# A change to a kernel

A Trainium2 kernel in raw Bass. Each change is traced through the code before it is run; then its result is given, and at the end why.

## The inputs

From the reference program:

~~~python
D_MODEL = 1024
BATCH = 1
SEQ = 512
DEPTH = 1
N_HEADS = 8
HEAD_DIM = 64
ATTN_WIDTH = N_HEADS * HEAD_DIM
MOBA_BLOCK = 256
MOBA_TOPK = 3
Q_CHUNK = 32
SGU_CHUNK = 128
SGU_GROUPS = 8
SGU_WIDTH = D_MODEL // 2
SGU_GROUP_DIM = SGU_WIDTH // SGU_GROUPS
N_BRANCHES = 2
IN_WIDTH = 3 * ATTN_WIDTH + 2 * SGU_WIDTH + N_BRANCHES * D_MODEL
N_EXPERTS = 32
EXPERT_TOPK = 4
D_EXPERT = D_MODEL
SWIGLU_LIMIT = 7.0
SWIGLU_ALPHA = 1.702
ROW_BLOCK = 128
NORM_EPS = 1e-5
kernel_name = "hybrid_moba_gmlp_moe_layer"
_drawn_inputs = setup_inputs
def setup_inputs(seed: int = 0) -> dict:
    key = jax.random.key(seed)
    ks = jax.random.split(key, 20)
    f32 = jnp.float32
    nrm = lambda k, shape, fan_in: jax.random.normal(k, shape, f32) * (fan_in ** -0.5)
    L = DEPTH
    return {
        "x": jax.random.normal(ks[0], (BATCH, SEQ, D_MODEL), f32),
        "mix_norm_g": 1.0 + 0.05 * jax.random.normal(ks[1], (L, D_MODEL), f32),
        "w_in": nrm(ks[2], (L, D_MODEL, IN_WIDTH), D_MODEL),
        "w_attn_out": nrm(ks[3], (L, ATTN_WIDTH, D_MODEL), ATTN_WIDTH),
        "sgu_ln_g": 1.0 + 0.05 * jax.random.normal(ks[4], (L, SGU_WIDTH), f32),
        "sgu_ln_b": 0.01 * jax.random.normal(ks[5], (L, SGU_WIDTH), f32),
        "w_spatial": nrm(ks[6], (L, SGU_GROUPS, SGU_CHUNK, SGU_CHUNK), SGU_CHUNK),
        "b_spatial": 1.0 + 0.01 * jax.random.normal(ks[7], (L, SGU_GROUPS, SGU_CHUNK), f32),
        "w_sgu_out": nrm(ks[8], (L, SGU_WIDTH, D_MODEL), SGU_WIDTH),
        "w_mix_out": nrm(ks[9], (L, D_MODEL, D_MODEL), D_MODEL),
        "ffn_norm_g": 1.0 + 0.05 * jax.random.normal(ks[10], (L, D_MODEL), f32),
        "w_router": nrm(ks[11], (L, D_MODEL, N_EXPERTS), D_MODEL),
        "b_router": 0.01 * jax.random.normal(ks[12], (L, N_EXPERTS), f32),
        "w_gate_up": nrm(ks[13], (L, N_EXPERTS, D_MODEL, 2 * D_EXPERT), D_MODEL),
        "b_gate_up": 0.01 * jax.random.normal(ks[14], (L, N_EXPERTS, 2 * D_EXPERT), f32),
        "w_down": nrm(ks[15], (L, N_EXPERTS, D_EXPERT, D_MODEL), D_EXPERT),
        "b_down": 0.01 * jax.random.normal(ks[16], (L, N_EXPERTS, D_MODEL), f32),
        "final_norm_g": 1.0 + 0.05 * jax.random.normal(ks[17], (D_MODEL,), f32),
    }
def setup_inputs(seed=0):
    import zlib
    import numpy as np
    out = dict(_drawn_inputs(seed))
    spreads = {}
    factors = {'sgu_ln_b': 3.551, 'b_spatial': 3.743, 'b_gate_up': 8.0, 'b_down': 8.0}
    for name, (base, spread) in spreads.items():
        noise = np.random.default_rng([zlib.crc32(name.encode()), seed]).standard_normal(out[name].shape)
        drawn = base * np.exp(spread * noise) if base else spread * noise
        out[name] = jnp.asarray(drawn.astype(out[name].dtype))
    for name, factor in factors.items():
        out[name] = (out[name] * factor).astype(out[name].dtype)
    return out
~~~

## The kernel

This version passes the check below. Parts that the changes do not touch are left out, as marked.

~~~python
from contextlib import ExitStack
import concourse.bass as bass
from concourse import mybir
F32 = mybir.dt.float32
F32R = mybir.dt.float32r
BF16 = mybir.dt.bfloat16
I32 = mybir.dt.int32
U32 = mybir.dt.uint32
ALU = mybir.AluOpType
ACT = mybir.ActivationFunctionType
AX_X = mybir.AxisListType.X
P = 128
D = 1024
KD = D // P
SEQ = 512
TT = SEQ // P
HEADS, HD = 8, 64
ATTN_W = HEADS * HD
SGU_W = D // 2
GROUPS = 8
E = 32
TOPK = 4
EPS = 1e-5
LIMIT, ALPHA = 7.0, 1.702
FAR = -1.0e30
SKIP = 65536.0
PIECE = 2048
N_IN = (3 * ATTN_W + 2 * SGU_W + 2 * D) // 256
N_MIX = N_IN + 2 + 2 + D // 256
RAW_A, SPLIT_A = 3, 2
RAW_B, SPLIT_B = 6, 4
EARLY = RAW_B + 2
PER_E = 12
GU_P = 8
MAX_OVER = (SEQ * TOPK) // (P + 1)
BLOCKS = 48
IDENT, DIST, ROUTE_CONSTS, LATE_CONSTS = 2, 4, 11, 18
CONSTS = 16 * (3 + GROUPS + 1)
assert E + MAX_OVER < BLOCKS and PER_E % RAW_B == 0 and PER_E % SPLIT_B == 0
def build(nc, x, mix_norm_g, w_in, w_attn_out, sgu_ln_g, sgu_ln_b, w_spatial, b_spatial, w_sgu_out, w_mix_out,
          ffn_norm_g, w_router, b_router, w_gate_up, b_gate_up, w_down, b_down, final_norm_g, out):
    ctx = ExitStack()
    with ctx:
        base = -(-nc.sbuf_base // 64) * 64
        count = [0]
        def at(offset, shape, dt, name):
            count[0] += 1
            return nc.alloc_sbuf_tensor_at(name, shape, dt, offset=base + offset)
        K = 1024
        raw = [at(8 * K * s, [P, PIECE], F32, f"raw{s}") for s in range(RAW_A)]
        whi = [at(24 * K + 8 * K * s, [P, PIECE], F32R, f"whi{s}") for s in range(SPLIT_A)]
        wlo = [at(40 * K + 8 * K * s, [P, PIECE], F32R, f"wlo{s}") for s in range(SPLIT_A)]
        h2 = at(56 * K, [P, TT, D], F32, "h2")
        qT = at(56 * K, [P, HEADS // 2, SEQ], F32, "qT")
        kT = at(64 * K, [P, HEADS // 2, SEQ], F32, "kT")
        S0 = 72 * K
        small_at = [S0]
        def small(shape, dt, name):
            n = 1
            for v in shape[1:]:
                n *= v
            size = -(-n * (2 if dt == BF16 else 4) // 64) * 64
            t = at(small_at[0], shape, dt, name)
            small_at[0] += size
            return t
        ident = small([P, P], F32, "ident")
        gcol = small([P, KD], F32, "gcol")
        fcol = small([P, KD], F32, "fcol")
        stat = small([P, 4, 8], F32, "stat")
        bn = small([P, TT, 6], F32, "bn")
        mv = small([P, TT, 2], F32, "mv")
        negmax = small([P, 2, 4], F32, "negmax")
        rowsum = small([P, 2, 4], F32, "rowsum")
        rinv = small([P, 2, 4], F32, "rinv")
        top8 = small([P, TT, 8], F32, "top8")
        idx8 = small([P, TT, 8], U32, "idx8")
        topw = small([P, TT, TOPK], F32, "topw")
        wsum = small([P, TT], F32, "wsum")
        xidx = small([P, BLOCKS], I32, "xidx")
        yidx = small([P, BLOCKS], I32, "yidx")
        expert_of = small([P, BLOCKS], I32, "expert_of")
        n_blocks = small([P, 1], I32, "n_blocks")
        cur_x = small([P, 1], I32, "cur_x")
        cur_y = small([P, 1], I32, "cur_y")
        late = small([P, 16], F32, "late")
        wlate = small([P, TT], F32, "wlate")
        xlast = small([P, 1], F32, "xlast")
        brow = small([P, E], F32, "brow")
        assert small_at[0] <= 76 * K, small_at[0]
        A0 = 76 * K
        xnh = at(A0, [P, KD, SEQ], F32R, "xnh")
        xnl = at(A0 + 16 * K, [P, KD, SEQ], F32R, "xnl")
        gates = at(A0 + 32 * K, [P, 2 * KD, SEQ], F32, "gates")
        x_in = at(A0 + 32 * K, [P, TT, D], F32, "x_in")
        xn = at(A0 + 48 * K, [P, TT, D], F32, "xn")
        v = at(A0 + 64 * K, [P, TT, ATTN_W], F32, "v")
        sgh = at(A0 + 64 * K, [P, 4, SEQ], F32R, "sgh")
        prob = at(A0 + 72 * K, [P, 1280], F32, "prob")
        probT = at(A0 + 77 * K, [P, 1280], F32, "probT")
        sgl = at(A0 + 72 * K, [P, 4, SEQ], F32R, "sgl")
        u = at(A0 + 82 * K, [P, 4, SEQ], F32, "u")
        vv = at(A0 + 90 * K, [P, TT, SGU_W], F32, "vv")
        wsp = at(A0 + 90 * K, [P, GROUPS, P], F32, "wsp")
        ah = at(A0 + 98 * K, [P, HEADS // 2, SEQ], F32R, "ah")
        al = at(A0 + 106 * K, [P, HEADS // 2, SEQ], F32R, "al")
        wspT = at(A0 + 114 * K, [P, GROUPS, P], F32, "wspT")
        dist = at(A0 + 118 * K, [P, SEQ], F32, "dist")
        lng = at(A0 + 120 * K, [P, SGU_W], F32, "lng")
        lnb = at(A0 + 122 * K, [P, SGU_W], F32, "lnb")
        bsp = at(A0 + 124 * K, [P, 4, P], F32, "bsp")
        assert 76 + 126 <= 207
        R0 = A0 + 64 * K
        hn = at(R0, [P, TT, D], F32, "hn")
        hT = at(R0 + 16 * K, [P, KD, SEQ], F32, "hT")
        wr = at(R0 + 32 * K, [P, KD, E], F32, "wr")
        frow = at(A0 + 60 * K, [P, D], F32, "frow")
        rt_at = [0]
        def region(offset):
            rt_at[0] = offset
        def rt(shape, dt, name):
            n = 1
            for w in shape[1:]:
                n *= w
            t = at(rt_at[0], shape, dt, name)
            rt_at[0] += -(-n * (2 if dt == BF16 else 4) // 64) * 64
            return t
        region(R0 + 33 * K)
        iota_e = rt([P, 48], F32, "iota_e")
        iota_s = rt([P, P], F32, "iota_s")
        pcol = rt([P, 1], F32, "pcol")
        kcol = rt([P, 16], F32, "kcol")
        before = rt([P, P], BF16, "before")
# ... lines 133 to 151 left out
        hot_v = rt([P, 16, 96], BF16, "hot_v")
        row = rt([P, 48], F32, "row")
        rnk = rt([P, 48], F32, "rnk")
        skp = rt([P, 48], F32, "skp")
        exf = rt([P, 16], F32, "exf")
# ... lines 157 to 164 left out
        seld = at(A0 + 56 * K + 512, [2 * E, P], F32R, "seld")
        selt = at(A0 + 57 * K, [2 * E, BLOCKS], F32, "selt")
        xgat = at(A0 + 60 * K, [P, D], F32, "xgat")
        B0 = A0 + 64 * K
# ... lines 169 to 183 left out
        ps = ctx.enter_context(nc.psum_tensor("ps", [P, 8, 512], F32))
        hn_dram = nc.dram_tensor("hn_dram", (SEQ, D), F32).ap()
        y_dram = nc.dram_tensor("y_dram", (SEQ * TOPK, D), F32).ap()
        def sem(name):
            return ctx.enter_context(nc.semaphore(name))
# ... lines 189 to 197 left out
        pool_made = sem("pool_made")
        dve_step = sem("dve_step")
# ... lines 200 to 216 left out
        xidx_ready, tables_ready = sem("xidx_ready"), sem("tables_ready")
        exps_in, exps_out = sem("exps_in"), sem("exps_out")
        bias_made = sem("bias_made")
        idx_copied, idx_seen, x_landed, y_stored = sem("idx_copied"), sem("idx_seen"), sem("x_landed"), sem("y_stored")
        selh_made, seld_made = sem("selh_made"), sem("seld_made")
        x_turned, xth_made, xtl_made = sem("x_turned"), sem("xth_made"), sem("xtl_made")
        gu_done, gate_made, up_made, sig_made, gu_mult, hid_made = (
            sem("gu_done"), sem("gate_made"), sem("up_made"), sem("sig_made"), sem("gu_mult"), sem("hid_made"))
# ... lines 225 to 240 left out
        def piece_source(n):
            if n < N_IN:
                return win[n], 8
            if n < N_IN + 2:
                return wao[n - N_IN], 4
            if n < N_IN + 4:
                return wso[n - N_IN - 2], 4
            return wmo[n - N_IN - 4], 8
        def mix_slot(n):
            k = piece_source(n)[1]
            return (whi[n % SPLIT_A][:].rearrange("p (k c) -> p k c", k=k),
                    wlo[n % SPLIT_A][:].rearrange("p (k c) -> p k c", k=k))
# ... lines 253 to 257 left out
        def y_load(i):
            return 2 * (i // 4) + i % 2, i // 2 % 2
        def y_slot(i):
            return (i + 4) % RAW_B
        def wait_task(eng, task):
            if ends_piece[task]:
                eng.wait_ge(piece_used, task_piece[task] + 1)
            else:
                eng.wait_ge(task_done, sum(not x for x in ends_piece[:task + 1]))
# ... lines 267 to 275 left out
        def _(sp):
            def expert_source(e, j):
                if j < GU_P:
                    return w_gate_up[0][e, j * P:(j + 1) * P, :]
                return w_down[0][e, (j - GU_P) * 256:(j - GU_P + 1) * 256, :].rearrange("(p two) c -> p (two c)", two=2)
# ... lines 281 to 314 left out
            def load(turn, j, expert):
                sp.wait_ge(low_made, (turn - 1) * PER_E + (M0 + GU_P + j - RAW_B + 1))
                sp.dma_start(raw_b[j % RAW_B][:], expert_source(expert, j % PER_E)).then_inc(raw_landed[j % RAW_B], 16)
# ... lines 318 to 329 left out
            for i in range(4):
                sp.wait_ge(low_made, nb * PER_E + (M0 + GU_P + i - PER_E - RAW_B + 1))
                sp.dma_start(raw_b[i][:], expert_source(last, GU_P + i)).then_inc(raw_landed[i], 16)
            sp.wait_ge(y_stored, nb * 16)
            for i in range(2 * TT):
                t, half = y_load(i)
# ... lines 336 to 345 left out
            sp.wait_ge(out_stored, 16 * TT)
        @block.gpsimd
        def _(pool):
            made = [0]
            def step(ins, wait=True):
                made[0] += 1
                ins.then_inc(pool_made, 1)
                if wait:
                    pool.wait_ge(pool_made, made[0])
            step(nc.gpsimd.memset(ident[:], 0.0))
            step(nc.gpsimd.affine_select(out=ident[:], in_=ident[:], compare_op=ALU.not_equal, fill=1.0, base=0,
                                         pattern=[[-1, P]], channel_multiplier=1))
            step(nc.gpsimd.iota(dist[:], pattern=[[1, SEQ]], base=-(SEQ - P), channel_multiplier=-1,
                                allow_small_or_imprecise_dtypes=True))
            step(nc.gpsimd.affine_select(out=dist[:], in_=dist[:], compare_op=ALU.is_ge, fill=FAR, base=SEQ - P,
                                         pattern=[[-1, SEQ]], channel_multiplier=1))
            pool.wait_ge(wspT_made, 2)
            nc.gpsimd.affine_select(out=wspT[:], in_=wspT[:], compare_op=ALU.is_ge, fill=0.0, base=0,
                                    pattern=[[0, GROUPS], [1, P]], channel_multiplier=-1).then_inc(wsp_masked, 1)
            pool.wait_ge(piece_used, N_IN + 4)
            pool.dma_start(wr[:], w_router[0].rearrange("(k p) e -> p k e", p=P)).then_inc(wr_loaded, 16)
            for half in range(2):
                pool.dma_start(biasr[half * E:(half + 1) * E, 0:2 * D], b_gate_up[0]).then_inc(bias_loaded, 16)
                pool.dma_start(biasr[half * E:(half + 1) * E, 2 * D:3 * D], b_down[0]).then_inc(bias_loaded, 16)
            step(nc.gpsimd.iota(iota_e[:], pattern=[[1, 48]], base=0, channel_multiplier=0,
                                allow_small_or_imprecise_dtypes=True))
            step(nc.gpsimd.iota(iota_s[:], pattern=[[1, P]], base=0, channel_multiplier=0,
                                allow_small_or_imprecise_dtypes=True))
            step(nc.gpsimd.iota(pcol[:], pattern=[[1, 1]], base=0, channel_multiplier=1,
                                allow_small_or_imprecise_dtypes=True))
            step(nc.gpsimd.iota(kcol[:], pattern=[[1, TT], [TT, TOPK]], base=1, channel_multiplier=0,
                                allow_small_or_imprecise_dtypes=True))
            step(nc.gpsimd.memset(onesb[:], 1.0))
            step(nc.gpsimd.memset(ones_e[:], 1.0))
            step(nc.gpsimd.affine_select(out=before[:], in_=onesb[:], compare_op=ALU.is_gt, fill=0.0, base=0,
                                         pattern=[[1, P]], channel_multiplier=-1))
            pool.wait_ge(ml_made, KD)
            pool.dma_start(frow[:], ffn_norm_g[0].rearrange("(o c) -> o c", o=1).broadcast_to((P, D))).then_inc(frow_loaded, 16)
            step(nc.gpsimd.memset(selt[:], 0.0))
            step(nc.gpsimd.affine_select(out=selt[:], in_=selt[:], compare_op=ALU.not_equal, fill=1.0, base=0,
                                         pattern=[[-1, BLOCKS]], channel_multiplier=1))
            step(nc.gpsimd.affine_select(out=selt[:], in_=selt[:], compare_op=ALU.not_equal, fill=1.0, base=-E,
                                         pattern=[[-1, BLOCKS]], channel_multiplier=1))
            last_token = nc.gpsimd.to_reg(SEQ - 1)
            last_row = nc.gpsimd.to_reg(SEQ * TOPK - 1)
            def gather(b, copies):
                nc.gpsimd.tensor_copy(cur_x[:], xidx[:, bass.ds(b, 1)]).then_inc(idx_copied, 1)
                pool.wait_ge(idx_copied, copies)
                pool.sem_inc(idx_seen, 1)
                pool.indirect_dma_start(out=xgat[:], out_offset=None, in_=hn_dram,
                                        in_offset=bass.IndirectOffsetOnAxis(ap=cur_x[:, 0:1].bitcast(U32), axis=0),
                                        bounds_check=last_token, oob_is_err=False).then_inc(x_landed, 16)
            def scatter(b, copies):
                nc.gpsimd.tensor_copy(cur_y[:], yidx[:, bass.ds(b, 1)]).then_inc(idx_copied, 1)
                pool.wait_ge(idx_copied, copies)
                pool.sem_inc(idx_seen, 1)
                pool.indirect_dma_start(out=y_dram, out_offset=bass.IndirectOffsetOnAxis(ap=cur_y[:, 0:1].bitcast(U32), axis=0),
                                        in_=yb[:], in_offset=None,
                                        bounds_check=last_row, oob_is_err=False).then_inc(y_stored, 16)
            def select(dst, e, signal):
                nc.gpsimd.tensor_copy(dst[:], selt[:, bass.ds(e, 1)].broadcast_to((2 * E, P))).then_inc(signal, 1)
            select(selh, 0, selh_made)
            select(seld, 0, seld_made)
            for t in range(TT):
                pool.wait_ge(hn_made, t + 1)
                pool.dma_start(hn_d[t], hn[:, t, :]).then_inc(hn_stored, 16)
            step(nc.gpsimd.memset(xgat[:], 0.0))
            pool.wait_ge(low_made, M0 + 1)
            for m in (1, 2):
                pool.wait_ge(high_made, M0 + m + 1)
                nc.gpsimd.tensor_tensor(wlo_b[m][:], raw_b[m][:], whi_b[m][:].bitcast(F32), ALU.subtract).then_inc(low_made, 1)
            pool.wait_ge(xidx_ready, 1)
            pool.wait_ge(hn_stored, 16 * TT)
            gather(0, 1)
            pool.wait_ge(x_turned, 1)
            gather(1, 2)
            pool.wait_ge(tables_ready, 1)
            nb = pool.value_load(n_blocks[0:1, 0:1], min_val=E, max_val=E + MAX_OVER)
            step(nc.gpsimd.memset(yb[:], 0.0))
            scatter(nb - 1, 3)
            pool.wait_ge(gu_done, 1)
            select(selh, 1, selh_made)
            pool.dma_start(gfin[:], final_norm_g.rearrange("(o c) -> o c", o=1).broadcast_to((P, D))).then_inc(bias_loaded, 16)
            nc.gpsimd.tensor_copy(xlast[:], xidx[:, bass.ds(nb - 1, 1)]).then_inc(pool_made, 1)
            nc.gpsimd.iota(iota_t[:], pattern=[[1, SEQ]], base=0, channel_multiplier=0,
                           allow_small_or_imprecise_dtypes=True).then_inc(pool_made, 1)
            with pool.Fori(1, nb) as e:
                now = pool.value_load(expert_of[0:1, bass.ds(e, 1)], min_val=0, max_val=E - 1)
                after = pool.value_load(expert_of[0:1, bass.ds(e + 1, 1)], min_val=0, max_val=E - 1)
                pool.wait_ge(x_turned, e + 1)
                pool.wait_ge(x_landed, e * 16 + 16)
                gather(e + 1, e * 2 + 2)
                pool.wait_ge(gu_done, e + 1)
                select(selh, after, selh_made)
                pool.wait_ge(y_made, e)
                scatter(e - 1, e * 2 + 3)
                select(seld, now, seld_made)
                pool.wait_ge(y_stored, e * 16 + 16)
            pool.wait_ge(x_landed, nb * 16 + 16)
        @block.scalar
        def _(act):
            def mix_high(n):
                act.wait_ge(raw_landed[n % RAW_A], 16 * (n // RAW_A + 1))
                if n >= SPLIT_A:
                    act.wait_ge(piece_used, n - SPLIT_A + 1)
                nc.scalar.activation(whi[n % SPLIT_A][:], raw[n % RAW_A][:], ACT.Copy).then_inc(high_made, 1)
            for t in range(TT + 1):
                if t < TT:
                    act.wait_ge(x_loaded[t], 16)
                    nc.scalar.activation(xn[:, t, :], x_in[:, t, :], ACT.Square, accum_out=stat[:, t, 0:1]).then_inc(sum_made, 1)
                if t >= 1:
                    act.wait_ge(mean_made, t)
                    nc.scalar.activation(stat[:, t - 1, 2:3], stat[:, t - 1, 1:2], ACT.Sqrt).then_inc(root_made, 1)
            act.wait_ge(gcol_loaded, 16)
            mix_high(0)
            for k in range(KD):
                act.wait_ge(xT_turned, k + 1)
                nc.scalar.activation(xnh[:, k, :], ps[:, k, :], ACT.Copy, scale=gcol[:, k:k + 1]).then_inc(xnh_made, 1)
            mix_high(1)
            def spatial_weights():
                for c in range(2):
                    act.wait_ge(wsp_turned, c + 1)
                    nc.scalar.activation(wspT[:, 4 * c:4 * c + 4, :], ps[:, 4 + c, :].rearrange("p (g t) -> p g t", g=4),
                                         ACT.Copy).then_inc(wspT_made, 1)
            def evac(task):
                wait_task(act, task)
                n, c = task // 2, task % 2
                src = ps[:, task % 4, :]
                if n < 2:
                    nc.scalar.activation(qT[:, task, :], src, ACT.Copy, scale=HD ** -0.5).then_inc(act_evac, 1)
                elif n < 4:
                    nc.scalar.activation(kT[:, task - 4, :], src, ACT.Copy).then_inc(act_evac, 1)
                elif n < 6:
                    nc.scalar.activation(v[:, 2 * c:2 * c + 2, (n - 4) * 256:(n - 3) * 256],
                                         src.rearrange("p (t d) -> p t d", t=2), ACT.Copy).then_inc(act_evac, 1)
                elif n < 8:
                    nc.scalar.activation(u[:, task - 12, :], src, ACT.Gelu).then_inc(act_evac, 1)
                elif n < 10:
                    nc.scalar.activation(vv[:, 2 * c:2 * c + 2, (n - 8) * 256:(n - 7) * 256],
                                         src.rearrange("p (t d) -> p t d", t=2), ACT.Gelu).then_inc(act_evac, 1)
                else:
                    nc.scalar.activation(gates[:, task - 20, :], src, ACT.Copy).then_inc(act_evac, 1)
            for n in range(N_IN):
                if n >= 1:
                    mix_high(n + 1)
                if n == 1:
                    spatial_weights()
                evac(2 * n)
                ht, hs = n - 10, n - 9
                if ht >= 0:
                    act.wait_ge(prob_turned, ht + 1)
# ... lines 497 to 525 left out
                act.wait_ge(merged, d + 1)
                nc.scalar.activation(xnh[:, d, :], gates[:, d, :], ACT.Copy).then_inc(mh_made, 1)
            mix_high(N_IN + 5)
            mix_high(N_IN + 6)
            act.wait_ge(bias_loaded, 16 * 4)
            nc.scalar.activation(bias[:], biasr[:], ACT.Copy).then_inc(bias_made, 1)
            mix_high(N_IN + 7)
            def high(j, s_raw, turns, free):
                act.wait_ge(raw_landed[s_raw], turns)
                act.wait_ge(piece_used, free)
                nc.scalar.activation(whi_b[j][:], raw_b[s_raw][:], ACT.Copy).then_inc(high_made, 1)
            mix_turns = [16 * len([i for i in range(N_MIX) if i % RAW_A == s]) if s < RAW_A else 0 for s in range(EARLY)]
            def first_high(m):
                high(m % SPLIT_B, m, mix_turns[m] + 16,
                     max(M0 - 2 + m + 1 if m < 2 else M0, M0 + m - SPLIT_B + 1))
            def square(t):
                nc.scalar.activation(hn[:, t, :], h2[:, t, :], ACT.Square, accum_out=stat[:, t, 0:1]).then_inc(h2_sum, 1)
            def turned(half):
                for b in range(4):
                    act.wait_ge(h2_turned, 4 * half + b + 1)
                    nc.scalar.activation(hT[:, 2 * b:2 * b + 2, half * 256:(half + 1) * 256],
                                         ps[:, 4 - 4 * half + b, :].rearrange("p (k s) -> p k s", k=2),
                                         ACT.Copy).then_inc(hT_made, 1)
            act.wait_ge(dve_evac, H2_DONE - 1)
            square(0)
            square(1)
            turned(0)
            first_high(0)
            act.wait_ge(dve_evac, H2_DONE)
            square(2)
            square(3)
            turned(1)
            act.wait_ge(h2_sum, 2 * TT)
            nc.scalar.activation(stat[:, :, 2:3], stat[:, :, 1:2], ACT.Sqrt).then_inc(h2_root, 1)
            act.wait_ge(rinv_made, 1)
            for t in range(TT):
                act.wait_ge(hg_made, t + 1)
                nc.scalar.activation(hn[:, t, :], hn[:, t, :], ACT.Copy, scale=stat[:, t, 3:4]).then_inc(hn_made, 1)
            first_high(1)
            first_high(2)
            first_high(3)
            act.wait_ge(exps_in, 1)
            nc.scalar.activation(topw[:], topw[:], ACT.Exp).then_inc(exps_out, 1)
            def tokens_high(e):
                act.wait_ge(x_turned, e + 1)
                nc.scalar.activation(xth[:], t_ps.rearrange("p (k s) -> p k s", k=KD), ACT.Copy).then_inc(xth_made, 1)
            def hidden_high(e):
                act.wait_ge(hid_turned, e + 1)
                nc.scalar.activation(hth[:], t_ps.rearrange("p (k s) -> p k s", k=KD), ACT.Copy).then_inc(hth_made, 1)
            def sigmoid(e):
                act.wait_ge(gate_made, e + 1)
                nc.scalar.activation(sg[:], gm[:], ACT.Sigmoid, scale=ALPHA).then_inc(sig_made, 1)
            def rows(e):
                act.wait_ge(y_done, e + 1)
                nc.scalar.activation(yb[:], y_ps, ACT.Copy).then_inc(y_made, 1)
            tokens_high(0)
            for m in range(4, GU_P):
                first_high(m)
            def loop_high(e, j):
                s_raw = j % RAW_B
                turns = mix_turns[s_raw] + 16 * (j // RAW_B + 2)
                act.wait_ge(raw_landed[s_raw], (e - 1) * (16 * PER_E // RAW_B) + turns)
                act.wait_ge(piece_used, (e - 1) * PER_E + (M0 + GU_P + j - SPLIT_B + 1))
                nc.scalar.activation(whi_b[(GU_P + j) % SPLIT_B][:], raw_b[s_raw][:], ACT.Copy).then_inc(high_made, 1)
            loop_high(1, 0)
            loop_high(1, 1)
            tokens_high(1)
            sigmoid(0)
            act.wait_ge(tables_ready, 1)
            nb = act.value_load(n_blocks[0:1, 0:1], min_val=E, max_val=E + MAX_OVER)
            act.wait_ge(y_stored, 16)
            with act.Fori(1, nb) as e:
                for j in range(PER_E):
                    loop_high(e, j + 2)
                    if j == 4:
                        hidden_high(e - 1)
                    if j == 8:
                        tokens_high(e + 1)
                    if j == 10:
                        sigmoid(e)
                rows(e - 1)
            loop_high(nb, 2)
            hidden_high(nb - 1)
            loop_high(nb, 3)
            act.wait_ge(y_done, nb)
            nc.scalar.activation(yh[:], y_ps, ACT.Copy).then_inc(yh_made, 1)
            for t in range(TT):
                act.wait_ge(late_added, t + 1)
                nc.scalar.activation(gm[:], h2[:, t, :], ACT.Square, accum_out=stat[:, t, 0:1]).then_inc(fin_sum, 1)
                act.wait_ge(fin_sum, 2 * t + 2)
                nc.scalar.activation(stat[:, t, 2:3], stat[:, t, 1:2], ACT.Sqrt).then_inc(fin_root, 1)
        @block.vector
        def _(dve):
            steps = [0]
            def link(ins):
                steps[0] += 1
                ins.then_inc(dve_step, 1)
                dve.wait_ge(dve_step, steps[0])
            def mix_low(n):
                dve.wait_ge(high_made, n + 1)
                nc.vector.tensor_tensor(wlo[n % SPLIT_A][:], raw[n % RAW_A][:], whi[n % SPLIT_A][:].bitcast(F32),
                                        ALU.subtract).then_inc(low_made, 1)
            for t in range(TT + 1):
                if t < TT:
                    dve.wait_ge(sum_made, t + 1)
                    nc.vector.tensor_scalar(stat[:, t, 1:2], stat[:, t, 0:1], 1.0 / D, EPS, ALU.mult, ALU.add).then_inc(mean_made, 1)
                if t >= 1:
                    dve.wait_ge(root_made, t)
                    link(nc.vector.reciprocal(stat[:, t - 1, 3:4], stat[:, t - 1, 2:3]))
                    nc.vector.tensor_scalar(xn[:, t - 1, :], x_in[:, t - 1, :], stat[:, t - 1, 3:4], None,
                                            ALU.mult).then_inc(xn_made, 1)
            dve.wait_ge(gcol_loaded, 16)
            mix_low(0)
            for k in range(KD):
                dve.wait_ge(xnh_made, k + 1)
                nc.vector.scalar_tensor_tensor(out=xnl[:, k, :], in0=ps[:, k, :], scalar=gcol[:, k:k + 1],
                                               in1=xnh[:, k, :].bitcast(F32), op0=ALU.mult, op1=ALU.subtract).then_inc(xnl_made, 1)
            mix_low(1)
            dve.wait_ge(pool_made, DIST)
            dve.wait_ge(consts_loaded, CONSTS)
            for n in range(N_IN):
                if n >= 1:
                    mix_low(n + 1)
                ht, hs = n - 10, n - 9
                if n == 10:
                    dve.wait_ge(act_evac, 20)
                    for t in range(TT):
                        link(nc.vector.bn_stats(bn[:, t, :], vv[:, t, :]))
                        link(nc.vector.bn_aggr(mv[:, t, :], bn[:, t, :]))
                        nc.vector.tensor_scalar(stat[:, t, 4:5], mv[:, t, 1:2], EPS, None, ALU.add).then_inc(ln_var, 1)
                if n == 11:
                    dve.wait_ge(ln_root, 1)
                    link(nc.vector.reciprocal(stat[:, :, 6:7], stat[:, :, 5:6]))
# ... lines 659 to 685 left out
            def gated_low(g):
                dve.wait_ge(sgh_made, g + 1)
                nc.vector.tensor_tensor(sgl[:, g, :], u[:, g, :], sgh[:, g, :].bitcast(F32), ALU.subtract).then_inc(sgl_made, 1)
# ... lines 689 to 709 left out
            def merged_low(d):
                dve.wait_ge(mh_made, d + 1)
                nc.vector.tensor_tensor(xnl[:, d, :], gates[:, d, :], xnh[:, d, :].bitcast(F32), ALU.subtract).then_inc(ml_made, 1)
# ... lines 713 to 726 left out
            def residual(n, c):
                task = 2 * N_IN + 20 + 2 * n + c
                wait_task(dve, task)
                part = h2[:, 2 * c:2 * c + 2, n * 256:(n + 1) * 256]
                nc.vector.tensor_tensor(part, part, ps[:, task % 4, :].rearrange("p (t d) -> p t d", t=2),
                                        ALU.add).then_inc(dve_evac, 1)
# ... lines 733 to 745 left out
            def low(s, s_raw, number):
                dve.wait_ge(high_made, number)
                nc.vector.tensor_tensor(wlo_b[s][:], raw_b[s_raw][:], whi_b[s][:].bitcast(F32), ALU.subtract).then_inc(low_made, 1)
            def first_low(m, before=0):
                if before:
                    dve.wait_ge(low_made, before)
                low(m % SPLIT_B, m, M0 + m + 1)
            def weighted(t):
                dve.wait_ge(h2_sum, t + 1)
                nc.vector.tensor_tensor(hn[:, t, :], h2[:, t, :], frow[:], ALU.mult).then_inc(hg_made, 1)
            def logits_turned(half):
                dve.wait_ge(lgT_done, half + 1)
                cols = slice(half * 256, (half + 1) * 256)
                nc.vector.tensor_copy(lgT[:, cols], ps[0:E, 4 + 3 * half, cols]).then_inc(lgT_made, 1)
# ... lines 760 to 774 left out
            dve.wait_ge(logits_done, 1)
            dve.wait_ge(pool_made, ROUTE_CONSTS)
            for t in range(TT):
                ins = nc.vector.scalar_tensor_tensor(out=logits[:, t, :], in0=ps[:, 5, t * E:(t + 1) * E], scalar=stat[:, t, 3:4],
# ... lines 779 to 784 left out
                ins = nc.vector.max_index(idx8[:, t, :], top8[:, t, :], logits[:, t, :])
            link(ins)
            idxf3 = idxf[:].rearrange("p (t r) -> p t r", t=TT)
            link(nc.vector.tensor_copy(idxf3, idx8[:, :, 0:TOPK]))
            nc.vector.tensor_tensor(topw[:], top8[:, :, 0:TOPK], top8[:, :, 0:1].broadcast_to((P, TT, TOPK)),
                                    ALU.subtract).then_inc(exps_in, 1)
            link(nc.vector.tensor_tensor(pick[:], idxf[:].unsqueeze(2).broadcast_to((P, 16, E)),
                                         iota_e[:, 0:E].unsqueeze(1).broadcast_to((P, 16, E)), ALU.is_equal))
            with nc.allow_low_precision("zeros and ones are exact in bfloat16"):
                nc.vector.tensor_reduce(chosen[:], pick[:].rearrange("p (t r) e -> p t e r", t=TT), AX_X, ALU.add).then_inc(chosen_made, 1)
            dve.wait_ge(counted, 1)
            link(nc.vector.tensor_tensor(prod[:].rearrange("p (t r) e -> p t r e", t=TT), pick[:].rearrange("p (t r) e -> p t r e", t=TT),
                                         ps[:, 6, 0:TT * E].rearrange("p (t e) -> p t e", t=TT).unsqueeze(2).broadcast_to((P, TT, TOPK, E)),
                                         ALU.mult))
            nc.vector.tensor_reduce(rpos[:], prod[:], AX_X, ALU.add)
            cnt = ps[:, 6, TT * E:TT * E + E]
            link(nc.vector.tensor_scalar(spill[:], cnt, float(P), None, ALU.is_gt))
            for q in (2, 3):
                link(nc.vector.scalar_tensor_tensor(out=spill[:], in0=cnt, scalar=float(P * q), in1=spill[:],
                                                    op0=ALU.is_gt, op1=ALU.add))
            link(nc.vector.tensor_tensor_scan(incl[:], ones_e[:], spill[:], 0.0, ALU.mult, ALU.add))
            link(nc.vector.scalar_tensor_tensor(out=first[:], in0=incl[:], scalar=float(E - 1), in1=spill[:],
                                                op0=ALU.add, op1=ALU.subtract))
            link(nc.vector.tensor_tensor(prod[:], pick[:], first[:].unsqueeze(1).broadcast_to((P, 16, E)), ALU.mult))
            nc.vector.tensor_reduce(rfirst[:], prod[:], AX_X, ALU.add)
            link(nc.vector.tensor_scalar(over[:], rpos[:], float(P), None, ALU.is_ge))
            link(nc.vector.scalar_tensor_tensor(out=lap[:], in0=rpos[:], scalar=float(P * 2), in1=over[:], op0=ALU.is_ge, op1=ALU.add))
            link(nc.vector.scalar_tensor_tensor(out=lap[:], in0=rpos[:], scalar=float(P * 3), in1=lap[:], op0=ALU.is_ge, op1=ALU.add))
            nc.vector.scalar_tensor_tensor(out=rslot[:], in0=lap[:], scalar=-float(P), in1=rpos[:], op0=ALU.mult, op1=ALU.add)
            link(nc.vector.tensor_tensor(rblk[:], lap[:], rfirst[:], ALU.add))
            link(nc.vector.tensor_tensor(rblk[:], rblk[:], idxf[:], ALU.subtract))
            link(nc.vector.tensor_tensor(rblk[:], rblk[:], over[:], ALU.mult))
            link(nc.vector.tensor_tensor(rblk[:], rblk[:], idxf[:], ALU.add))
            nc.vector.tensor_tensor(hot_s[:], rslot[:].unsqueeze(2).broadcast_to((P, 16, P)),
                                    iota_s[:].unsqueeze(1).broadcast_to((P, 16, P)), ALU.is_equal)
            link(nc.vector.tensor_tensor(hot_b[:], rblk[:].unsqueeze(2).broadcast_to((P, 16, 48)),
                                         iota_e[:].unsqueeze(1).broadcast_to((P, 16, 48)), ALU.is_equal))
            nc.vector.tensor_scalar(hot_v[:, :, 0:48], hot_b[:], pcol[:, 0:1], None, ALU.mult)
            nc.vector.tensor_tensor(hot_v[:, :, 48:96], hot_b[:], kcol[:].unsqueeze(2).broadcast_to((P, 16, 48)),
                                    ALU.mult).then_inc(hot_made, 1)
            dve.wait_ge(exps_out, 1)
            link(nc.vector.tensor_reduce(wsum[:], topw[:], AX_X, ALU.add))
            link(nc.vector.reciprocal(wsum[:], wsum[:]))
            link(nc.vector.tensor_tensor(topw[:], topw[:], wsum[:].unsqueeze(2).broadcast_to((P, TT, TOPK)), ALU.mult))
            dve.wait_ge(table_done, 1)
            a_, b_ = ps[:, 7, 0:48], ps[:, 7, 48:96]
            nc.vector.tensor_scalar(skp[:], b_, 0.5, SKIP, ALU.is_lt, ALU.mult)
            link(nc.vector.tensor_scalar(rnk[:], b_, 4.5, None, ALU.is_gt))
            link(nc.vector.scalar_tensor_tensor(out=rnk[:], in0=b_, scalar=8.5, in1=rnk[:], op0=ALU.is_gt, op1=ALU.add))
            link(nc.vector.scalar_tensor_tensor(out=rnk[:], in0=b_, scalar=12.5, in1=rnk[:], op0=ALU.is_gt, op1=ALU.add))
            link(nc.vector.scalar_tensor_tensor(out=row[:], in0=b_, scalar=float(P), in1=skp[:], op0=ALU.mult, op1=ALU.add))
            link(nc.vector.scalar_tensor_tensor(out=row[:], in0=row[:], scalar=-float(P), in1=a_, op0=ALU.add, op1=ALU.add))
            nc.vector.scalar_tensor_tensor(out=xidx[:], in0=rnk[:], scalar=-float(SEQ), in1=row[:], op0=ALU.mult,
                                           op1=ALU.add).then_inc(xidx_ready, 1)
            nc.vector.tensor_copy(yidx[:], row[:])
            link(nc.vector.tensor_tensor(ended[:], incl[:].unsqueeze(1).broadcast_to((P, 16, E)),
                                         iota_e[:, 0:16].unsqueeze(2).broadcast_to((P, 16, E)), ALU.is_le))
            link(nc.vector.tensor_reduce(exf[:], ended[:], AX_X, ALU.add))
            nc.vector.tensor_scalar(expert_of[:, E:BLOCKS], exf[:], float(E - 1), None, ALU.min)
            nc.vector.tensor_copy(expert_of[:, 0:E], iota_e[:, 0:E])
            link(nc.vector.tensor_scalar(nbf[:], incl[:, E - 1:E], float(E), None, ALU.add))
            nc.vector.tensor_copy(n_blocks[:], nbf[:]).then_inc(tables_ready, 1)
            link(nc.vector.tensor_scalar(late[:], rblk[:], nbf[:, 0:1], -1.0, ALU.subtract, ALU.is_equal))
            topw16 = topw[:].rearrange("p t r -> p (t r)")
            link(nc.vector.tensor_tensor(late[:], late[:], topw16, ALU.mult))
            nc.vector.tensor_reduce(wlate[:], late[:].rearrange("p (t r) -> p t r", t=TT), AX_X, ALU.add)
            link(nc.vector.tensor_tensor(topw16, topw16, late[:], ALU.subtract))
            def tokens_low(e):
                dve.wait_ge(xth_made, e + 1)
                nc.vector.tensor_tensor(xtl[:], t_ps.rearrange("p (k s) -> p k s", k=KD), xth[:].bitcast(F32),
                                        ALU.subtract).then_inc(xtl_made, 1)
            def hidden_low(e):
                dve.wait_ge(hth_made, e + 1)
                nc.vector.tensor_tensor(htl[:], t_ps.rearrange("p (k s) -> p k s", k=KD), hth[:].bitcast(F32),
                                        ALU.subtract).then_inc(htl_made, 1)
            def gate(e):
                dve.wait_ge(gu_done, e + 1)
                nc.vector.tensor_scalar(gm[:], gu_ps[:, 0, :], LIMIT, None, ALU.min).then_inc(gate_made, 1)
            def up(e):
                nc.vector.tensor_scalar(um[:], gu_ps[:, 1, :], LIMIT, -LIMIT, ALU.min, ALU.max).then_inc(up_made, 1)
            def product(e):
                dve.wait_ge(up_made, e + 1)
                nc.vector.scalar_tensor_tensor(out=um[:], in0=um[:], scalar=1.0, in1=gm[:], op0=ALU.add,
                                               op1=ALU.mult).then_inc(gu_mult, 1)
            def hidden(e):
                dve.wait_ge(gu_mult, e + 1)
                dve.wait_ge(sig_made, e + 1)
                nc.vector.tensor_tensor(hid[:], um[:], sg[:], ALU.mult).then_inc(hid_made, 1)
            tokens_low(0)
            first_low(3, M0 + 3)
            for m in range(4, 8):
                first_low(m)
            def loop_low(e, j):
                s, s_raw = (GU_P + j) % SPLIT_B, j % RAW_B
                dve.wait_ge(high_made, (e - 1) * PER_E + (M0 + GU_P + j + 1))
                nc.vector.tensor_tensor(wlo_b[s][:], raw_b[s_raw][:], whi_b[s][:].bitcast(F32), ALU.subtract).then_inc(low_made, 1)
            loop_low(1, 0)
            loop_low(1, 1)
            gate(0)
            up(0)
            tokens_low(1)
            nb = dve.value_load(n_blocks[0:1, 0:1], min_val=E, max_val=E + MAX_OVER)
            with dve.Fori(1, nb) as e:
                for j in range(PER_E):
                    loop_low(e, j + 2)
# ... lines 890 to 905 left out
            loop_low(nb, 3)
            dve.wait_ge(pool_made, LATE_CONSTS)
            nc.vector.tensor_scalar(hot_t[:], iota_t[:], xlast[:, 0:1], None, ALU.is_equal).then_inc(hot_t_made, 1)
            def halves_of_last():
                dve.wait_ge(yh_made, 1)
                nc.vector.tensor_tensor(yl[:], y_ps, yh[:].bitcast(F32), ALU.subtract).then_inc(yl_made, 1)
            def final_norm(t):
                dve.wait_ge(fin_sum, 2 * t + 1)
                nc.vector.tensor_scalar(stat[:, t, 1:2], stat[:, t, 0:1], 1.0 / D, EPS, ALU.mult, ALU.add).then_inc(fin_sum, 1)
                dve.wait_ge(fin_root, t + 1)
                link(nc.vector.reciprocal(stat[:, t, 3:4], stat[:, t, 2:3]))
                nc.vector.scalar_tensor_tensor(out=h2[:, t, :], in0=h2[:, t, :], scalar=stat[:, t, 3:4], in1=gfin[:],
                                               op0=ALU.mult, op1=ALU.mult).then_inc(fin_made, 1)
            def add_last(t):
                dve.wait_ge(late_placed, t + 1)
                dve.wait_ge(acc_made, 8 * (t // 2) + 8)
                nc.vector.scalar_tensor_tensor(out=h2[:, t, :], in0=ps[:, 2 * t:2 * t + 2, :].rearrange("p b c -> p (b c)"),
                                               scalar=wlate[:, t:t + 1], in1=h2[:, t, :], op0=ALU.mult,
                                               op1=ALU.add).then_inc(late_added, 1)
# ... lines 925 to 946 left out
        def _(pe):
            def three(out_ap, sta, mov, first, last):
                nc.tensor.matmul(out_ap, sta[0], mov[0], start=first, stop=False)
                nc.tensor.matmul(out_ap, sta[0], mov[1], start=False, stop=False)
                return nc.tensor.matmul(out_ap, sta[1], mov[0], start=False, stop=last)
            def wait_bank(task):
                if task < 4:
                    return
                if task - 4 < 2 * N_IN:
                    pe.wait_ge(act_evac, task - 3)
                else:
                    pe.wait_ge(dve_evac, task - 4 - 2 * N_IN + 1)
            def turned_task(n, c, task, mov, kt, col):
                wait_bank(task)
                hi, lo = mix_slot(n)
                for k in range(kt):
                    if task == 0:
                        pe.wait_ge(xnl_made, k + 1)
                    ins = three(ps[:, task % 4, :], (hi[:, k, col:col + P], lo[:, k, col:col + P]),
                                (mov[0][:, k, :], mov[1][:, k, :]), k == 0, k == kt - 1)
                ins.then_inc(piece_used if ends_piece[task] else task_done, 1)
# ... lines 968 to 980 left out
            def turn_h2(half):
                pe.wait_ge(dve_evac, H2_DONE - 1 + half)
                for b in range(4):
                    for k in (2 * b, 2 * b + 1):
                        for i in range(2):
                            a = (k % 2) * 256 + i * P
                            ins = nc.tensor.transpose(ps[:, 4 - 4 * half + b, a:a + P], h2[:, 2 * half + i, k * P:(k + 1) * P], ident[:])
                    ins.then_inc(h2_turned, 1)
            pe.wait_ge(pool_made, IDENT)
            for t in range(TT):
                pe.wait_ge(xn_made, t + 1)
# ... lines 992 to 995 left out
            def turn_spatial():
                pe.wait_ge(wsp_loaded, 16)
                for c in range(2):
                    for g in range(4):
                        ins = nc.tensor.transpose(ps[:, 4 + c, g * P:(g + 1) * P], wsp[:, 4 * c + g, :], ident[:])
                    ins.then_inc(wsp_turned, 1)
# ... lines 1002 to 1014 left out
            def turn_prob(h):
                pe.wait_ge(prob_made, 4 * h + 4)
                for i in range(TT):
                    for j in range(i + 1):
                        a = pt_at[j] + (i - j) * P
                        ins = nc.tensor.transpose(ps46[:, a:a + P], prob[:, sc_sb[i] + j * P:sc_sb[i] + (j + 1) * P], ident[:])
                ins.then_inc(prob_turned, 1)
            def weigh(h):
                pe.wait_ge(probT_made, h + 1)
                pe.wait_ge(act_evac, 12)
                if h >= 1:
                    pe.wait_ge(al_made, h)
                q = (h % 2) * 64
                for j in range(TT):
                    ins = nc.tensor.matmul(ps[q:q + 64, 7, j * P:SEQ], v[:, j, h * HD:(h + 1) * HD],
                                           probT[:, pt_at[j]:pt_at[j] + SEQ - j * P], start=(j == 0), stop=(j == TT - 1))
                ins.then_inc(head_done, 1)
# ... lines 1032 to 1099 left out
            def turn_tokens(landed, used):
                pe.wait_ge(x_landed, landed)
                pe.wait_ge(htl_made, used) if used is not None else None
                for k in range(KD):
                    ins = nc.tensor.transpose(t_ps[:, k * P:(k + 1) * P], xgat[:, k * P:(k + 1) * P], ident[:])
                ins.then_inc(x_turned, 1)
            def turn_hidden(e, tokens):
                pe.wait_ge(hid_made, e + 1)
                pe.wait_ge(xtl_made, tokens)
                for k in range(KD):
                    a = (k // 2) * 256 + k % 2
                    ins = nc.tensor.transpose(t_ps[:, k * P:(k + 1) * P], hid[:, a:a + 255:2], ident[:])
                ins.then_inc(hid_turned, 1)
            def gate_up_ready(e, tokens):
                pe.wait_ge(xtl_made, tokens)
                if e is not None:
                    pe.wait_ge(gate_made, e)
                    pe.wait_ge(up_made, e)
            def gate_up_bias(sel):
                pe.wait_ge(selh_made, sel)
                for q in range(4):
                    ins = nc.tensor.matmul(ps[:, q, :], selh[:], bias[:, q * 512:(q + 1) * 512], start=False, stop=True)
                ins.then_inc(gu_done, 1)
            def gate_up_piece(j, s, number):
                pe.wait_ge(low_made, number)
                for q in range(4):
                    cols = slice(q * 512, (q + 1) * 512)
                    ins = three(ps[:, q, :], (xth[:, j, :], xtl[:, j, :]), (whi_b[s][:, cols], wlo_b[s][:, cols]),
                                j == 0, False)
                ins.then_inc(piece_used, 1)
            def down_ready(halves):
                pe.wait_ge(htl_made, halves)
            def down_bias(sel):
                pe.wait_ge(seld_made, sel)
                for q in range(2):
                    ins = nc.tensor.matmul(ps[:, 6 + q, :], seld[:], bias[:, 2 * D + q * 512:2 * D + (q + 1) * 512],
                                           start=False, stop=True)
                ins.then_inc(y_done, 1)
            def down_piece(i, s, number):
                pe.wait_ge(low_made, number)
                for two in range(2):
                    k = 2 * i + two
                    for q in range(2):
                        cols = slice(two * D + q * 512, two * D + (q + 1) * 512)
                        ins = three(ps[:, 6 + q, :], (hth[:, k, :], htl[:, k, :]), (whi_b[s][:, cols], wlo_b[s][:, cols]),
                                    k == 0, False)
                ins.then_inc(piece_used, 1)
# ... lines 1147 to 1184 left out
_INS = ["x", "mix_norm_g", "w_in", "w_attn_out", "sgu_ln_g", "sgu_ln_b", "w_spatial", "b_spatial", "w_sgu_out", "w_mix_out",
        "ffn_norm_g", "w_router", "b_router", "w_gate_up", "b_gate_up", "w_down", "b_down", "final_norm_g"]
def kernel(**inputs):
# ... lines 1188 to 1192 left out
    for name in _INS:
        a = np.ascontiguousarray(inputs[name])
        arrays[f"in_{name}"] = a
        args.append(nc.dram_tensor(f"in_{name}", a.shape, mybir.dt.from_np(a.dtype), kind="ExternalInput").ap())
    args.append(nc.dram_tensor("out_0", (1, SEQ, D), F32, kind="ExternalOutput").ap())
# ... lines 1198 to 1201 left out
~~~

## The check

Each version is built for the chip and then run in the instruction-level simulator with its race detector on. The run must end, and the outputs must be finite and agree with the reference within bounds. A version can fail by a data race, a semaphore race, a deadlock, NaN or inf, wrong values, a read of memory that it has not written, or a refusal by the build. The simulator fills memory that was never written with NaN and refuses most reads of bytes that still belong to an earlier tile. The race detector takes semaphore waits and drains, with what follows from them, as order. Queue order serves between TensorE's matmuls and transposes, except in the row-tile case below; on another engine it does not order a compute instruction's write after an earlier compute instruction's read, whatever the distance. It also counts as data races, when nothing orders them, two engines on one PSUM bank and 32-partition quadrant, reads included; two matmuls from different row tiles of one tiling mode into one bank and quadrant; and two Pool instructions in which different Q7 cores both read or both write the same 16 partitions, the cores being counted from each operand's start partition. A wait on an engine's compute instruction covers its earlier compute instructions. Most reads of SBUF or PSUM bytes last written under another tensor's name are refused, padding included.

## Change 1, to the kernel above

~~~diff
--- before.py
+++ after.py
@@ -34,7 +34,7 @@
 GU_P = 8
 MAX_OVER = (SEQ * TOPK) // (P + 1)
 BLOCKS = 48
-IDENT, DIST, ROUTE_CONSTS, LATE_CONSTS = 2, 4, 11, 18
+IDENT, DIST, ROUTE_CONSTS, LATE_CONSTS = 2, 4, 11, 19
 CONSTS = 16 * (3 + GROUPS + 1)
 assert E + MAX_OVER < BLOCKS and PER_E % RAW_B == 0 and PER_E % SPLIT_B == 0
 def build(nc, x, mix_norm_g, w_in, w_attn_out, sgu_ln_g, sgu_ln_b, w_spatial, b_spatial, w_sgu_out, w_mix_out,
@@ -76,7 +76,7 @@
         idx8 = small([P, TT, 8], U32, "idx8")
         topw = small([P, TT, TOPK], F32, "topw")
         wsum = small([P, TT], F32, "wsum")
-        xidx = small([P, BLOCKS], I32, "xidx")
+        xidx = small([P, BLOCKS + 1], I32, "xidx")
         yidx = small([P, BLOCKS], I32, "yidx")
         expert_of = small([P, BLOCKS], I32, "expert_of")
         n_blocks = small([P, 1], I32, "n_blocks")
@@ -409,6 +409,7 @@
             for t in range(TT):
                 pool.wait_ge(hn_made, t + 1)
                 pool.dma_start(hn_d[t], hn[:, t, :]).then_inc(hn_stored, 16)
+            step(nc.gpsimd.memset(xidx[:], int(SKIP)))
             step(nc.gpsimd.memset(xgat[:], 0.0))
             pool.wait_ge(low_made, M0 + 1)
             for m in (1, 2):
@@ -429,19 +430,21 @@
             nc.gpsimd.tensor_copy(xlast[:], xidx[:, bass.ds(nb - 1, 1)]).then_inc(pool_made, 1)
             nc.gpsimd.iota(iota_t[:], pattern=[[1, SEQ]], base=0, channel_multiplier=0,
                            allow_small_or_imprecise_dtypes=True).then_inc(pool_made, 1)
+            pool.wait_ge(x_turned, 2)
+            gather(2, 4)
             with pool.Fori(1, nb) as e:
                 now = pool.value_load(expert_of[0:1, bass.ds(e, 1)], min_val=0, max_val=E - 1)
                 after = pool.value_load(expert_of[0:1, bass.ds(e + 1, 1)], min_val=0, max_val=E - 1)
-                pool.wait_ge(x_turned, e + 1)
-                pool.wait_ge(x_landed, e * 16 + 16)
-                gather(e + 1, e * 2 + 2)
                 pool.wait_ge(gu_done, e + 1)
                 select(selh, after, selh_made)
+                pool.wait_ge(x_turned, e + 2)
+                pool.wait_ge(x_landed, e * 16 + 32)
+                gather(e + 2, e * 2 + 3)
                 pool.wait_ge(y_made, e)
-                scatter(e - 1, e * 2 + 3)
+                pool.wait_ge(y_stored, e * 16)
+                scatter(e - 1, e * 2 + 4)
                 select(seld, now, seld_made)
-                pool.wait_ge(y_stored, e * 16 + 16)
-            pool.wait_ge(x_landed, nb * 16 + 16)
+            pool.wait_ge(x_landed, nb * 16 + 32)
         @block.scalar
         def _(act):
             def mix_high(n):
@@ -575,8 +578,9 @@
             def sigmoid(e):
                 act.wait_ge(gate_made, e + 1)
                 nc.scalar.activation(sg[:], gm[:], ACT.Sigmoid, scale=ALPHA).then_inc(sig_made, 1)
-            def rows(e):
+            def rows(e, stored):
                 act.wait_ge(y_done, e + 1)
+                act.wait_ge(y_stored, stored)
                 nc.scalar.activation(yb[:], y_ps, ACT.Copy).then_inc(y_made, 1)
             tokens_high(0)
             for m in range(4, GU_P):
@@ -593,7 +597,6 @@
             sigmoid(0)
             act.wait_ge(tables_ready, 1)
             nb = act.value_load(n_blocks[0:1, 0:1], min_val=E, max_val=E + MAX_OVER)
-            act.wait_ge(y_stored, 16)
             with act.Fori(1, nb) as e:
                 for j in range(PER_E):
                     loop_high(e, j + 2)
@@ -603,7 +606,7 @@
                         tokens_high(e + 1)
                     if j == 10:
                         sigmoid(e)
-                rows(e - 1)
+                rows(e - 1, e * 16)
             loop_high(nb, 2)
             hidden_high(nb - 1)
             loop_high(nb, 3)
@@ -834,7 +837,7 @@
             link(nc.vector.scalar_tensor_tensor(out=rnk[:], in0=b_, scalar=12.5, in1=rnk[:], op0=ALU.is_gt, op1=ALU.add))
             link(nc.vector.scalar_tensor_tensor(out=row[:], in0=b_, scalar=float(P), in1=skp[:], op0=ALU.mult, op1=ALU.add))
             link(nc.vector.scalar_tensor_tensor(out=row[:], in0=row[:], scalar=-float(P), in1=a_, op0=ALU.add, op1=ALU.add))
-            nc.vector.scalar_tensor_tensor(out=xidx[:], in0=rnk[:], scalar=-float(SEQ), in1=row[:], op0=ALU.mult,
+            nc.vector.scalar_tensor_tensor(out=xidx[:, 0:BLOCKS], in0=rnk[:], scalar=-float(SEQ), in1=row[:], op0=ALU.mult,
                                            op1=ALU.add).then_inc(xidx_ready, 1)
             nc.vector.tensor_copy(yidx[:], row[:])
             link(nc.vector.tensor_tensor(ended[:], incl[:].unsqueeze(1).broadcast_to((P, 16, E)),
~~~

### Trace

1. The hunks in order.
- `LATE_CONSTS` 18 to 19 (semaphore `pool_made`).
- `xidx` grows from 48 to 49 columns, I32, in the small region.
- Pool gains `step(nc.gpsimd.memset(xidx[:], int(SKIP)))` between the `hn` stores and the `xgat` memset.
- Pool issues `gather(2, 4)` before the loop. In the loop the gather moves after `select(selh, ...)` and targets block e+2. The `y_stored` wait moves to before the scatter, and the final `x_landed` target rises by 16.
- `rows` takes a `stored` count and waits on `y_stored`. The single wait for 16 before ACT's loop goes.
- The call becomes `rows(e - 1, e * 16)`.
- DVE's `xidx` write is narrowed to `xidx[:, 0:BLOCKS]`.

2. `pool_made` count. There are 2 steps for `ident` and 2 for `dist` (4). Four iotas, two memsets and `before` give 11, and three steps on `selt` give 14. The new `xidx` memset gives 15, `xgat` 16, `yb` 17, `xlast` 18 and `iota_t` 19. That equals the new `LATE_CONSTS`, and `ROUTE_CONSTS` at 11 lies before the insertion.

3. Space. `xidx` goes from 192 to 196 bytes, padded to 256. The small region in bytes: `ident` 512, `gcol`+`fcol` 128, `stat` 128, `bn` 128, `mv` 64, the three softmax tensors 192, `top8`+`idx8` 256, `topw`+`wsum` 128, `xidx` 256, `yidx`+`expert_of` 384, `n_blocks`, `cur_x`, `cur_y` 192, `late`, `wlate`, `xlast` 192, `brow` 128. The total is 2688 against 4096, so it fits.

4. Index range of the gather. The loop runs e = 1 to nb-1, so the largest block is nb+1. With nb at most 32+15 = 47, the index is at most 48, which is the new last column. It holds 65536, above `last_token` = 511, and `oob_is_err=False` drops those rows. Column 48 is written under the name `xidx` by Pool itself and waited for by `step`, so no unwritten read arises.

5. `idx_copied`. `gather(0)` 1, `gather(1)` 2, `scatter(nb-1)` 3, `gather(2)` 4. Trip e=1: gather expects 2+3 = 5 and scatter 6. Trip e=10: 23 and 24, after 22 earlier copies. Trip nb-1: 2nb+1 and 2nb+2. All match.

6. `x_landed` and `xgat`. Before trip 1 three gathers give 48, and the wait is 16+32 = 48. At e=10 twelve gathers give 192, and the wait is 160+32 = 192. At the end nb+2 gathers give 16nb+32, the final wait. Does a gather overwrite `xgat` before PE has turned it? `gather(e+2)` follows `x_turned >= e+2`, the turning of block e+1. `gather(2)` follows `x_turned >= 2`, which PE reaches after its own `x_landed` wait, so `cur_x` is free as well. That wait was formerly the first gating wait of trip 1 and adds no new need.

7. Could the new order deadlock? ACT has `tokens_high(e + 1)` at j=8 and `rows(e - 1)` at the end of trip e, so block e+1 is turned before ACT reaches `y_made` = e. Pool waits `gu_done >= e+1`, then `x_turned >= e+2`, then `y_made >= e`. The token data for that turning was gathered one trip earlier. PE's main loop lies in the omitted lines, but no printed line makes the turning depend on anything Pool issues later in that trip.

8. `yb` and `cur_y`. Before trip e's scatter, e scatters have been issued: the zero one plus blocks 0 to e-2. `pool.wait_ge(y_stored, e * 16)` therefore covers all of them before `cur_y` is rewritten. ACT's `rows(e - 1, e * 16)` waits for the same number before it writes `yb`. At e=1 that is 16, the zero-row scatter, replacing the removed wait. At the end nb scatters match SP's `sp.wait_ge(y_stored, nb * 16)`. The Trainium skill's page on DMA says only a full count of 16 means that all data has landed, and each target is the full total issued, so no partial count can satisfy it.

9. The new memset against DVE's table write. Pool now writes all 49 columns of `xidx`, and DVE writes columns 0 to 47. What orders them? Pool's memset comes after `hn_made >= 4`, and its completion is `pool_made` = 15. Pool's own `xidx_ready` wait comes later and orders nothing here. For the order memset before table write, DVE must observe, directly or through another engine, something Pool signals after the memset.

10. Printed DVE waits up to the `xidx` write: `logits_done`, `pool_made >= 11`, `counted`, `exps_out`, `table_done` and its own links. `pool_made >= 11` is met by the `before` step, long before count 15. `exps_out` comes from ACT after `first_high(1..3)`, whose waits are `raw_landed` and `piece_used`. `counted` and `table_done` come from PE on `chosen_made` and `hot_made` data, whose Pool-made inputs lie within the first 11 steps.

11. Could `hn_stored` supply the edge? Those DMAs are issued before the memset, so their completion says nothing about it. Could `low_made`? Pool's own halves for m=1 and 2 would, and `first_low(3, M0 + 3)` waits for them. That call stands after `tokens_low(0)`, beyond the `xidx` write. `xgat` data reaches PE only after `xidx_ready`. The omitted DVE and PE lines around routing could hold another wait, but the old code had no shared bytes there that would need one.

12. The reverse order does not exist either: Pool waits on nothing from the table write before its memset. The Trainium skill's overview states that engines run in parallel and synchronise only through semaphores. The two writes overlap on 48 columns of 128 partitions with no order. In time the memset probably finishes first, so values would likely be right, but the race detector takes only waits as order.

13. Remaining places. The memset is I32 in SBUF on Pool, legal, with 65536 exact. The `select(selh, ...)` move keeps its `gu_done` guard. `seld` still follows `y_made >= e`, which ACT signals after `y_done`.

14. Weighing. Counts, bounds, space and the rotated loop all hold. The one fault is the write-after-write on `xidx` between Pool's memset and DVE's `scalar_tensor_tensor`. It exists on every schedule, since no printed wait connects them, and arises before the expert loop. Forecast: a data race is reported; the residual doubt is an unseen wait in the omitted lines.

Verdict before the run: it fails with a data race (chance of passing: 17 in 100).

### Result

The version failed with a data race.

~~~text
RaceCondition: Single-core race (core 0)
WRITE(xidx_72) without proper synchronization with prior op WRITE(xidx_72) which is Pool instruction #33, but this WRITE is only synchronized with Pool instructions through #22.
Prior Instruction I-640 :  PL Memset out=[dt.int32@xidx_72_set:[[49, 128], [1, 49]]] mode=Const constant=65536  update:S[pool_made]++1
Current Instruction I-1870 : DVE TensorScalarPtr wait:S[dve_step]>=89 out=[dt.int32@xidx_72_set:[[49, 128], [1, 48]]] in=[dt.float32@rnk_133_set:[[48, 128], [1, 48]], -512, dt.float32@row_132_set:[[48, 128], [1, 48]]] op0=AluOpType.mult reverse0=False op1=AluOpType.add reverse1=False apply_transpose=False is_tensor_scalar_addr=False is_scalar_tensor_tensor=True is_tensor_tensor_scan=False negate_second_output=False  update:S[xidx_ready]++1
~~~

## Trying a fix

Steps 9 to 12 found it: I-640, the added Memset, writes 49 columns of `xidx`; I-1870, DVE's table write, covers 48 of them, ordered with Pool only through #22, not #33. Only column 48 needs Pool's value, so narrowing the memset removes the overlap without another wait.

~~~diff
--- before.py
+++ after.py
@@ -410,5 +410,5 @@
                 pool.wait_ge(hn_made, t + 1)
                 pool.dma_start(hn_d[t], hn[:, t, :]).then_inc(hn_stored, 16)
-            step(nc.gpsimd.memset(xidx[:], int(SKIP)))
+            step(nc.gpsimd.memset(xidx[:, BLOCKS:BLOCKS + 1], int(SKIP)))
             step(nc.gpsimd.memset(xgat[:], 0.0))
             pool.wait_ge(low_made, M0 + 1)
~~~

Pool then writes only column 48 and DVE only columns 0 to 47, so the two writes share no byte. The largest gathered column, nb+1, is at most 48 and stays written. The memset remains one step, so `LATE_CONSTS` stays 19, and no space changes. The new risk is a fault in the rotated loop that the first run never reached; the printed counts for `x_landed`, `idx_copied` and `y_stored` agree, but PE's loop is left out. Chance of passing: 87 in 100.

The patched version passed the check.

The run confirms that the narrowed memset removes the data race and that the rotated loop completes with its counts; the patched version was not run on a chip. The patch cures the fault by making the written bytes disjoint, with no added wait. It gives up only the prefill of columns 0 to 47, which DVE's table write replaces in full. The rotated gather and the moved `y_stored` wait were not tested apart.

## Why change 1 failed

Two engines that write the same bytes need an order between the writes; the check takes only semaphore waits and drains, with what follows from them, as order. Before the change DVE alone wrote `xidx`, and `pool.wait_ge(xidx_ready, 1)` ordered Pool's reads after that write.

The Trainium skill's overview calls unsynchronised access to the same memory a real hazard. A memset landing after the table write would turn indices into 65536, gathers would drop rows, and values would be wrong. No wait decides which of the two writes lands first.

The trace in hindsight. The forecast was right, and steps 9 to 12 decided it. The recounts hold: `LATE_CONSTS` 19, 2688 bytes, index 48, copies 23 and 24 at e=10, `x_landed` 192. Step 7 leans on left-out PE lines, and step 11 left open whether a hidden wait stood in the left-out routing lines; the message settles that none ordered the two writes. Step 10's list starts at `logits_done` and leaves out DVE's earlier printed waits, such as the one for `DIST`; by the message none of those orders the memset either. Step 12 says that the detector takes only waits as order, but it takes drains as well. The patched version keeps the rotated gather and scatter and passes, so the simulator found no fault, for the inputs it ran, in what steps 5 to 8 trace.

To carry over. When a change prefills a padded buffer on one engine whose body another engine writes, check that waits or drains, directly or through another engine, put the prefill before the other engine's write, or confine the prefill to the padding.
